# A change to a kernel

A Trainium2 kernel in Tile. Each change is traced through the code before it is run; then its result is given, and at the end why.

## The inputs

From the reference program:

~~~python
D_MODEL = 1024
BATCH = 1
SEQ = 256
DEPTH = 1
SSM_WIDTH = D_MODEL // 2
SSM_GROUP = 16
SSM_GROUPS = SSM_WIDTH // SSM_GROUP
SSM_STATE = 64
DT_MIN = 1e-3
DT_MAX = 1e-1
ATTN_HEADS = 8
HEAD_DIM = 64
ATTN_WIDTH = ATTN_HEADS * HEAD_DIM
MOBA_BLOCK = 256
MOBA_TOPK = 3
Q_CHUNK = 16
D_FF = 4 * D_MODEL
RMS_EPS = 1e-6
NEG_INF = -1e30
IN_COLS = SSM_WIDTH + 3 * ATTN_WIDTH + 2 * D_MODEL
kernel_name = "hybrid_s5_moba_gated_block"
_drawn_inputs = setup_inputs
def setup_inputs(seed: int = 0) -> dict:
    key = jax.random.key(seed)
    ks = jax.random.split(key, 24)
    f32 = jnp.float32
    def nrm(k, shape, scale):
        return jax.random.normal(k, shape, f32) * scale
    def gain(k):
        return 1.0 + 0.01 * jax.random.normal(k, (DEPTH, D_MODEL), f32)
    x = jax.random.normal(ks[0], (BATCH, SEQ, D_MODEL), f32)
    lam_re = -0.5 + 0.01 * jax.random.normal(ks[1], (DEPTH, SSM_GROUPS, SSM_STATE), f32)
    lam_im = (math.pi * jnp.arange(SSM_STATE, dtype=f32))[None, None, :] \
        + 0.01 * jax.random.normal(ks[2], (DEPTH, SSM_GROUPS, SSM_STATE), f32)
    log_dt = jax.random.uniform(ks[3], (DEPTH, SSM_GROUPS), f32,
                                minval=math.log(DT_MIN), maxval=math.log(DT_MAX))
    return {
        "x": x,
        "g_pre_mix": gain(ks[4]),
        "w_in": nrm(ks[5], (DEPTH, D_MODEL, IN_COLS), D_MODEL ** -0.5),
        "lam_re": lam_re,
        "lam_im": lam_im,
        "log_dt": log_dt,
        "b_re": nrm(ks[6], (DEPTH, SSM_GROUPS, SSM_STATE, SSM_GROUP), (2 * SSM_GROUP) ** -0.5),
        "b_im": nrm(ks[7], (DEPTH, SSM_GROUPS, SSM_STATE, SSM_GROUP), (2 * SSM_GROUP) ** -0.5),
        "c_re": nrm(ks[8], (DEPTH, SSM_GROUPS, SSM_GROUP, SSM_STATE), (2 * SSM_STATE) ** -0.5),
        "c_im": nrm(ks[9], (DEPTH, SSM_GROUPS, SSM_GROUP, SSM_STATE), (2 * SSM_STATE) ** -0.5),
        "d_skip": nrm(ks[10], (DEPTH, SSM_WIDTH), 1.0),
        "w_glu": nrm(ks[11], (DEPTH, SSM_WIDTH, SSM_WIDTH), SSM_WIDTH ** -0.5),
        "b_glu": nrm(ks[12], (DEPTH, SSM_WIDTH), 0.01),
        "w_branch_a": nrm(ks[13], (DEPTH, SSM_WIDTH, D_MODEL), SSM_WIDTH ** -0.5),
        "w_branch_b": nrm(ks[14], (DEPTH, ATTN_WIDTH, D_MODEL), ATTN_WIDTH ** -0.5),
        "w_out": nrm(ks[15], (DEPTH, D_MODEL, D_MODEL), D_MODEL ** -0.5),
        "g_post_mix": gain(ks[16]),
        "g_pre_ffn": gain(ks[17]),
        "w_ff1": nrm(ks[18], (DEPTH, D_MODEL, D_FF), D_MODEL ** -0.5),
        "w_ff2": nrm(ks[19], (DEPTH, D_FF, D_MODEL), D_FF ** -0.5),
        "g_post_ffn": gain(ks[20]),
    }
def setup_inputs(seed=0):
    import zlib
    import numpy as np
    out = dict(_drawn_inputs(seed))
    spreads = {}
    factors = {'g_pre_mix': 5.971,
     'lam_re': 200.0,
     'b_glu': 62.422,
     'g_post_mix': 200.0,
     'g_pre_ffn': 200.0,
     'g_post_ffn': 200.0,
     'lam_im': 35.56,
     'log_dt': 40.056,
     'b_re': 50.28,
     'b_im': 50.416,
     'c_re': 50.008,
     'c_im': 49.168}
    for name, (base, spread) in spreads.items():
        noise = np.random.default_rng([zlib.crc32(name.encode()), seed]).standard_normal(out[name].shape)
        drawn = base * np.exp(spread * noise) if base else spread * noise
        out[name] = __import__('jax').numpy.asarray(drawn.astype(out[name].dtype))
    for name, factor in factors.items():
        out[name] = (out[name] * factor).astype(out[name].dtype)
    return out
~~~

## The kernel

This version passes the check below.

~~~python
from contextlib import ExitStack
import numpy as np
import concourse.bass as bass
import concourse.tile as tile
from concourse import mybir
from concourse._compat import with_exitstack
F32 = mybir.dt.float32
F32R = mybir.dt.float32r
I32 = mybir.dt.int32
AF = mybir.ActivationFunctionType
ALU = mybir.AluOpType
AX = mybir.AxisListType
PSUM = bass.MemoryType.PSUM
P = 128
T = 256
D = 1024
KT = D // P
NI = 16
L = 4
NB = T // L
EPS = 1e-6
NEG = -1e30
MAGIC = 12582912.0
TWO_PI = 6.283185307179586
C1 = 6.28125
C2 = 0.0019350051879882812
C3 = 3.019916e-07
C23 = TWO_PI - C1
PI_IN = 3.1415925
HALVES = ((slice(0, 64), slice(0, 16)), (slice(64, 128), slice(16, 32)))
def bcast(t, n):
    return t.unsqueeze(2).to_broadcast([P, t.shape[1], n])
def interleave(*gens):
    gens = list(gens)
    while gens:
        for g in list(gens):
            if next(g, "end") == "end":
                gens.remove(g)
def pair_b(t):
    return t.unsqueeze(1).to_broadcast([P, 2, T])
class Background:
    def __init__(self):
        self.tasks = []
        self.now = 0
    def add(self, gen):
        self.tasks.append([gen, 0])
    def run(self, budget):
        self.now += 1
        for t in list(self.tasks):
            while budget > 0 and t[1] <= self.now:
                c = next(t[0], None)
                if c is None:
                    self.tasks.remove(t)
                    break
                if isinstance(c, tuple):
                    t[1] = self.now + c[1]
                else:
                    budget -= c
    def finish(self, gen):
        for t in list(self.tasks):
            if t[0] is gen:
                for _ in gen:
                    pass
                self.tasks.remove(t)
@with_exitstack
def tile_hybrid_block(ctx, tc, a, out, taps=None):
    nc = tc.nc
    ctx.enter_context(tc.manual_schedule())
    taps = taps or {}
    def tap(name, t):
        if name in taps:
            nc.sync.dma_start(out=taps[name], in_=t)
    const = ctx.enter_context(tc.tile_pool(name="const", bufs=1))
    wts = ctx.enter_context(tc.tile_pool(name="wts", bufs=1))
    small = ctx.enter_context(tc.tile_pool(name="small", bufs=2))
    ps_acc = ctx.enter_context(tc.tile_pool(name="ps_acc", bufs=4, space=PSUM))
    ps_aux = ctx.enter_context(tc.tile_pool(name="ps_aux", bufs=4, space=PSUM))
    def acc():
        t = ps_acc.tile([P, 2, T], F32, name="acc")
        return t
    def aux(shape=(P, 2, T)):
        t = ps_aux.tile(list(shape), F32, name="aux", tag="aux")
        return t
    W_IN = ("ssm", "k", "q", "v", "ga0", "ga1", "gb0", "gb1")
    srcs = {n: a["w_in"][c] for c, n in enumerate(W_IN)}
    srcs.update(glu=a["w_glu"], ba0=a["w_ba"][0], ba1=a["w_ba"][1], bb0=a["w_bb"][0], bb1=a["w_bb"][1],
                wo0=a["w_out"][0], wo1=a["w_out"][1])
    G = 8
    for g in range(G):
        srcs["ff1_%d" % g] = a["w_ff1"][g]
        srcs["ff2_%d" % g] = a["w_ff2"][g]
    order = list(W_IN) + ["bb0", "glu", "bb1", "ba0", "ba1", "wo0", "wo1", "ff1_0"]
    for g in range(1, G):
        order += ["ff1_%d" % g, "ff2_%d" % (g - 1)]
    order.append("ff2_%d" % (G - 1))
    pieces = []
    for n in order:
        flat = srcs[n].rearrange("p k n -> p (k n)")
        pieces += [flat[:, c:c + 1024] for c in range(0, flat.shape[1], 1024)]
    RAW, HL, BUDGET = 3, 5, 1.6
    raws, hls = [], []
    bg = Background()
    state = {"i": 0}
    def load(upto):
        while len(raws) < min(upto, len(pieces)):
            j = len(raws)
            raw = wts.tile([P, 1024], F32, name="w_raw", bufs=RAW)
            raws.append(raw)
            for c in ((0, 512), (512, 1024)) if j == 0 else ((0, 1024),):
                nc.sync.dma_start(out=raw[:, c[0]:c[1]], in_=pieces[j][:, c[0]:c[1]])
    def split_piece(upto):
        while len(hls) < min(upto, len(pieces)):
            j = len(hls)
            load(j + 1)
            hi, lo = hl_tiles()
            nc.scalar.activation(hi, raws[j], AF.Copy)
            nc.vector.tensor_sub(lo, raws[j], hi.bitcast(F32))
            load(j + 1 + RAW)
    def hl_tiles():
        hi = wts.tile([P, 1024], F32R, name="w_hi", bufs=HL)
        lo = wts.tile([P, 1024], F32R, name="w_lo", bufs=HL)
        hls.append((hi, lo))
        return hi, lo
    def split_half(j, h):
        hi, lo = hl_tiles() if h == 0 else hls[j]
        cs = slice(512 * h, 512 * h + 512)
        nc.scalar.activation(hi[:, cs], raws[j][:, cs], AF.Copy)
        nc.vector.tensor_sub(lo[:, cs], raws[j][:, cs], hi[:, cs].bitcast(F32))
    def piece(budget=BUDGET, ahead=3):
        i = state["i"]
        state["i"] += 1
        split_piece(i + 1 + ahead)
        bg.run(budget)
        return hls[i]
    def three(o, wh, wl, xh, xl, start, stop):
        nc.tensor.matmul(o, lhsT=wh, rhs=xh, start=start, stop=False)
        nc.tensor.matmul(o, lhsT=wh, rhs=xl, start=False, stop=False)
        nc.tensor.matmul(o, lhsT=wl, rhs=xh, start=False, stop=stop)
    def chunk(kts, xh, xl, get=acc, budget=BUDGET, tail=False):
        ps = [get(), get()]
        for kp in range(kts // 2):
            hi, lo = piece(budget)
            last = kp == kts // 2 - 1
            km = ([(k2, m) for m in range(4) for k2 in range(2)] if tail and last
                  else [(k2, m) for k2 in range(2) for m in range(4)])
            for k2, m in km:
                kt = 2 * kp + k2
                ws = slice(512 * k2 + P * m, 512 * k2 + P * m + P)
                three(ps[m // 2][:, m % 2, :], hi[:, ws], lo[:, ws], xh[:, kt, :], xl[:, kt, :],
                      start=(kt == 0 and m % 2 == 0), stop=(kt == kts - 1 and m % 2 == 1))
        return ps
    spar = const.tile([P, 3, NI], F32, name="spar")
    cols = const.tile([P, 36], F32, name="cols")
    shp = const.tile([P, 448], F32, name="shp")
    dsk = const.tile([32, NI, 32], F32, name="dsk")
    nc.scalar.dma_start(out=cols, in_=a["cols"])
    nc.scalar.dma_start(out=spar, in_=a["spar"])
    nc.gpsimd.dma_start(out=shp, in_=a["shp"])
    nc.gpsimd.dma_start(out=dsk, in_=a["dskip"])
    g_pre, g_post, g_pre_f, g_post_f = (cols[:, 8 * i:8 * i + 8] for i in range(4))
    b_glu = cols[:, 32:36]
    ident = shp[:, 0:128]
    mask = shp[:, 128:384]
    aidx = shp[:, 384:448]
    ones = const.tile([P, 2], F32, name="ones")
    nc.vector.memset(ones, 1.0)
    mhalf = const.tile([P, 2], F32, name="mhalf")
    nc.vector.memset(mhalf, -0.5)
    half_pi = const.tile([P, 1], F32, name="half_pi")
    nc.vector.memset(half_pi, 1.5707963267948966)
    warm = const.tile([P, 1], F32, name="warm")
    nc.scalar.activation(warm, half_pi, AF.Sin)
    def add_sums(ss, sq, first, last):
        for tt in range(2):
            nc.tensor.matmul(ss[:, tt:tt + 1], lhsT=sq[:, tt * P:(tt + 1) * P], rhs=ones[:, 0:1],
                             start=(first and tt == 0), stop=(last and tt == 1))
    def rstd_col(ss):
        ms = small.tile([P, 2], F32, name="ms")
        nc.vector.tensor_scalar(ms, ss, 1.0 / D, EPS, op0=ALU.mult, op1=ALU.add)
        rc = small.tile([P, 2], F32, name="rc", bufs=1)
        nc.gpsimd.tensor_tensor(rc, ms, mhalf, op=ALU.pow)
        return rc
    def rstd_rows(rc):
        pb = aux()
        for tt in range(2):
            nc.tensor.matmul(pb[:, 0, tt * P:(tt + 1) * P], lhsT=rc[:, tt:tt + 1].to_broadcast([P, P]),
                             rhs=ident, start=(tt == 0), stop=(tt == 1))
        return pb[:, 0, :]
    def split(hi, lo, src):
        nc.scalar.activation(hi, src, AF.Copy)
        nc.vector.tensor_sub(lo, src, hi.bitcast(F32))
    gates = ctx.enter_context(tc.tile_pool(name="gates", bufs=1))
    sg = [gates.tile([P, KT, T], F32, name="sg%d" % i) for i in range(2)]
    phase1 = ExitStack()
    qkv = phase1.enter_context(tc.tile_pool(name="qkv", bufs=1))
    qT = qkv.tile([P, 4, T], F32, name="qT")
    kT = qkv.tile([P, 4, T], F32, name="kT")
    v_tok = qkv.tile([P, 2, 512], F32, name="v_tok")
    u = qkv.tile([P, 4, L, NB], F32, name="u", tag="uv")
    xh = qkv.tile([P, KT, T], F32R, name="xh")
    xl = qkv.tile([P, KT, T], F32R, name="xl")
    att = Attention(nc, phase1.enter_context(tc.tile_pool(name="att", bufs=1)), mask, ident, aux)
    s5_pool = ExitStack()
    sp = s5_pool.enter_context(tc.tile_pool(name="s5", bufs=1))
    s5 = S5(nc, sp, aux, ident, aidx, half_pi, dsk, tap)
    s5.load(a["bc"])
    xT = sp.tile([P, KT, T], F32, name="xT", tag="Tl")
    nc.sync.dma_start(out=xT[:, 0, :], in_=a["x"][:, 0, :])
    load(1)
    nc.sync.dma_start(out=xT[:, 1, :], in_=a["x"][:, 1, :])
    for j in range(1, 4):
        nc.sync.dma_start(out=xT[:, 2 * j:2 * j + 2, :], in_=a["x"][:, 2 * j:2 * j + 2, :])
        load(j + 1 if j < 3 else 3)
    xw = sp.tile([P, 2, 2, T], F32, name="xw", tag="tA")
    xsum = xw[:, 0]
    def x_tile(kt):
        nc.scalar.activation(xh[:, kt, :], xT[:, kt, :], AF.Copy, scale=g_pre[:, kt:kt + 1])
        nc.vector.scalar_tensor_tensor(xl[:, kt, :], in0=xT[:, kt, :], scalar=g_pre[:, kt:kt + 1],
                                       in1=xh[:, kt, :].bitcast(F32), op0=ALU.mult, op1=ALU.subtract)
    def x_square(j):
        sq = xw[:, 1] if j else xsum
        x2 = xT[:, 2 * j:2 * j + 2, :]
        nc.gpsimd.tensor_tensor(sq, x2, x2, op=ALU.mult)
        if j:
            nc.gpsimd.tensor_tensor(xsum, xsum, sq, op=ALU.add)
    x_tile(0)
    split_half(0, 0)
    x_tile(1)
    split_half(0, 1)
    for j in range(4):
        x_square(j)
        s5.zero(j)
        if 0 < j < 3:
            x_tile(2 * j)
            x_tile(2 * j + 1)
            split_piece(j + 1)
        if j == 1:
            s5.exp_dt(spar)
    s5.angles()
    x_tile(6)
    x_tile(7)
    def x_norm():
        yield "lag", 3
        ss = aux((P, 2))
        for m in range(2):
            add_sums(ss, xsum[:, m, :], first=(m == 0), last=(m == 1))
        state["rs_c"] = rstd_col(ss)
        yield 0.1
    rs_b = small.tile([P, T], F32, name="rs_b", tag="rs_b", bufs=1)
    xn_task = x_norm()
    bg.add(xn_task)
    yv = {}
    def s5_first():
        s5.sines()
        yield "lag", 2
        s5.powers()
        yield "lag", 1
        s5.matrices()
        yield from s5.rotation(0)
    first_task = s5_first()
    bg.add(first_task)
    ps = chunk(KT, xh, xl)
    bg.finish(xn_task)
    rs_c = state["rs_c"]
    nc.scalar.activation(rs_b, rstd_rows(rs_c), AF.Copy)
    for m in range(4):
        nc.vector.tensor_tensor(u[:, m].rearrange("p b a -> p a b"),
                                ps[m // 2][:, m % 2, :].rearrange("p (a b) -> p a b", b=L),
                                rs_b.rearrange("p (a b) -> p a b", b=L), op=ALU.mult)
    tap("u", u)
    def s5_rest():
        bg.finish(first_task)
        for q in range(4):
            for be in range(4):
                nc.sync.dma_start(out=s5.U4[32 * be:32 * be + 32, q::4, :],
                                  in_=u[32 * q:32 * q + 32, :, 3 - be, :])
                if be % 2 and q < 2:
                    yield "lag", 1
        yield "lag", 1
        yield from s5.transposes(qkv.tile([P, 2, NI, 32], F32, name="B0", tag="uv"))
        yield from s5.states(0)
        yield from s5.rotation(1)
        yield from s5.local()
        yield from s5.outputs(0)
        yield from s5.states(1)
        yield from s5.outputs(1)
        yv["v"] = v = qkv.tile([P, 4, L, NB], F32, name="v", tag="uv")
        for b in range(4):
            for q in range(4):
                eng = nc.sync if q % 2 else nc.scalar
                eng.dma_start(out=v[32 * q:32 * q + 32, :, b, :], in_=s5.y[32 * b:32 * b + 32, q::4, :])
            yield 1.0
    s5_task = s5_rest()
    bg.add(s5_task)
    def evac(dst, ps):
        for j in range(2):
            nc.vector.tensor_tensor(dst[:, 2 * j:2 * j + 2, :], ps[j], pair_b(rs_b), op=ALU.mult)
    evac(kT, chunk(KT, xh, xl))
    evac(qT, chunk(KT, xh, xl))
    att_task = att.run(qT, kT, v_tok)
    bg.add(att_task)
    pv = [acc(), acc()]
    pvf = [t.rearrange("p a b -> p (a b)") for t in pv]
    for kp in range(4):
        hi, lo = piece()
        for k2 in range(2):
            kt = 2 * kp + k2
            ws = slice(512 * k2, 512 * k2 + 512)
            for tt in range(2):
                ts = slice(tt * P, tt * P + P)
                nc.tensor.matmul(pvf[tt], lhsT=xh[:, kt, ts], rhs=hi[:, ws], start=(kt == 0), stop=False)
                nc.tensor.matmul(pvf[tt], lhsT=xh[:, kt, ts], rhs=lo[:, ws], start=False, stop=False)
                nc.tensor.matmul(pvf[tt], lhsT=xl[:, kt, ts], rhs=hi[:, ws], start=False, stop=(kt == KT - 1))
    for tt in range(2):
        nc.scalar.activation(v_tok[:, tt, :], pvf[tt], AF.Copy, scale=rs_c[:, tt:tt + 1])
    def gate(g, c):
        ps = chunk(KT, xh, xl)
        for j in range(2):
            s = sg[g][:, 4 * c + 2 * j:4 * c + 2 * j + 2, :]
            nc.vector.tensor_tensor(s, ps[j], pair_b(rs_b), op=ALU.mult)
    def sigmoid(g, c):
        for j in range(2):
            s = sg[g][:, 4 * c + 2 * j:4 * c + 2 * j + 2, :]
            nc.scalar.activation(s, s, AF.Sigmoid)
    for g in range(2):
        for c in range(2):
            gate(g, c)
    bg.finish(s5_task)
    bg.finish(att_task)
    s5_pool.close()
    yb_h, yb_l = att.yb_h, att.yb_l
    v = yv["v"]
    tap("vT", v)
    mid = phase1.enter_context(tc.tile_pool(name="mid", bufs=1))
    v_h = mid.tile([P, 4, T], F32R, name="v_h")
    v_l = mid.tile([P, 4, T], F32R, name="v_l")
    ya_h = mid.tile([P, 4, T], F32R, name="ya_h")
    ya_l = mid.tile([P, 4, T], F32R, name="ya_l")
    mg_h = mid.tile([P, KT, T], F32R, name="mg_h")
    mg_l = mid.tile([P, KT, T], F32R, name="mg_l")
    vf = v.rearrange("p m b a -> p m (b a)")
    for j in range(2):
        js = slice(2 * j, 2 * j + 2)
        split(v_h[:, js, :], v_l[:, js, :], vf[:, js, :])
    def branch_b(c):
        pb = chunk(4, yb_h, yb_l)
        for j in range(2):
            s = sg[1][:, 4 * c + 2 * j:4 * c + 2 * j + 2, :]
            nc.vector.tensor_tensor(s, pb[j], s, op=ALU.mult)
    sigmoid(1, 0)
    branch_b(0)
    sigmoid(1, 1)
    ps = chunk(4, v_h, v_l)
    sigmoid(0, 0)
    sigmoid(0, 1)
    for m in range(4):
        sgl = mid.tile([P, L, NB], F32, name="sgl", bufs=2)
        nc.scalar.activation(sgl.rearrange("p b a -> p (b a)"), ps[m // 2][:, m % 2, :], AF.Sigmoid,
                             bias=b_glu[:, m:m + 1])
        nc.vector.tensor_tensor(sgl, sgl, v[:, m], op=ALU.mult)
        split(ya_h[:, m, :].rearrange("p (a b) -> p b a", b=L),
              ya_l[:, m, :].rearrange("p (a b) -> p b a", b=L), sgl)
    branch_b(1)
    for c in range(2):
        pa = chunk(4, ya_h, ya_l)
        for j in range(2):
            ms = slice(4 * c + 2 * j, 4 * c + 2 * j + 2)
            nc.vector.tensor_tensor(sg[0][:, ms, :], pa[j], sg[0][:, ms, :], op=ALU.mult)
            nc.vector.tensor_tensor(sg[0][:, ms, :], sg[0][:, ms, :], sg[1][:, ms, :], op=ALU.add)
            split(mg_h[:, ms, :], mg_l[:, ms, :], sg[0][:, ms, :])
    mix = sg[1]
    msum = small.tile([P, T], F32, name="msum", bufs=1)
    def square_sums(ss, m, src, dst, g, n=8):
        sq = small.tile([P, T], F32, name="sq1", bufs=3)
        nc.scalar.activation(sq, src, AF.Square)
        if dst is not None:
            nc.scalar.activation(dst, src, AF.Copy, scale=g[:, m:m + 1])
        if m == 0:
            nc.gpsimd.tensor_copy(msum, sq)
        elif m < 6:
            nc.gpsimd.tensor_tensor(msum, msum, sq, op=ALU.add)
        else:
            if m == 6:
                add_sums(ss, msum, first=True, last=False)
            add_sums(ss, sq, first=False, last=(m == 7))
    ss = None
    for c in range(2):
        ps = chunk(KT, mg_h, mg_l, tail=(c == 1))
        if c == 1:
            ss = aux((P, 2))
        for m in range(4):
            square_sums(ss, 4 * c + m, ps[m // 2][:, m % 2, :], mix[:, 4 * c + m, :], g_post)
    rm = rstd_rows(rstd_col(ss))
    phase1.close()
    ffn = ctx.enter_context(tc.tile_pool(name="ffn", bufs=1))
    xres = ffn.tile([P, KT, T], F32, name="xres")
    nc.sync.dma_start(out=xres, in_=a["x"])
    hf = ffn.tile([P, KT, T], F32, name="hf")
    h_h = ffn.tile([P, KT, T], F32R, name="h_h")
    h_l = ffn.tile([P, KT, T], F32R, name="h_l")
    for m in range(KT):
        nc.vector.tensor_tensor(mix[:, m, :], mix[:, m, :], rm, op=ALU.mult)
        eng = nc.gpsimd if m % 2 else nc.vector
        eng.tensor_tensor(hf[:, m, :], mix[:, m, :], xres[:, m, :], op=ALU.add)
        nc.scalar.activation(h_h[:, m, :], hf[:, m, :], AF.Copy, scale=g_pre_f[:, m:m + 1])
        nc.vector.scalar_tensor_tensor(h_l[:, m, :], in0=hf[:, m, :], scalar=g_pre_f[:, m:m + 1],
                                       in1=h_h[:, m, :].bitcast(F32), op0=ALU.mult, op1=ALU.subtract)
    po = [acc() for _ in range(4)]
    rh_b = small.tile([P, T], F32, name="rh_b", tag="rs_b", bufs=1)
    def ff1(g):
        ps = chunk(KT, h_h, h_l, get=aux)
        if g == 0:
            ss = aux((P, 2))
            for m in range(KT):
                square_sums(ss, m, hf[:, m, :], None, None)
            nc.scalar.activation(rh_b, rstd_rows(rstd_col(ss)), AF.Copy)
        f_h = ffn.tile([P, 4, T], F32R, name="f_h", bufs=2)
        f_l = ffn.tile([P, 4, T], F32R, name="f_l", bufs=2)
        for j in range(2):
            js = slice(2 * j, 2 * j + 2)
            r = ffn.tile([P, 2, T], F32, name="r", bufs=2)
            nc.vector.scalar_tensor_tensor(r, in0=ps[j], scalar=0.0, in1=pair_b(rh_b),
                                           op0=ALU.max, op1=ALU.mult)
            nc.scalar.activation(f_h[:, js, :], r, AF.Square)
            nc.gpsimd.tensor_tensor(r, r, r, op=ALU.mult)
            nc.vector.tensor_sub(f_l[:, js, :], r, f_h[:, js, :].bitcast(F32))
        return f_h, f_l
    def ff2(g, f_h, f_l):
        last = g == G - 1
        ws = [piece() for _ in range(4)] if last else None
        for k, m in ([(k, m) for m in range(8) for k in range(4)] if last
                     else [(k, m) for k in range(4) for m in range(8)]):
            if not last and m == 0:
                hi, lo = piece()
            elif last:
                hi, lo = ws[k]
            s = slice(P * m, P * m + P)
            three(po[m // 2][:, m % 2, :], hi[:, s], lo[:, s], f_h[:, k, :], f_l[:, k, :],
                  start=(g == 0 and k == 0 and m % 2 == 0), stop=(last and k == 3 and m % 2 == 1))
    prev = None
    for g in range(G):
        cur = ff1(g)
        if prev is not None:
            ff2(g - 1, *prev)
        prev = cur
    ff2(G - 1, *prev)
    fg = sg[0]
    ss = aux((P, 2))
    for m in range(KT):
        square_sums(ss, m, po[m // 2][:, m % 2, :], fg[:, m, :], g_post_f)
    rf = rstd_rows(rstd_col(ss))
    for m in range(KT):
        nc.vector.tensor_tensor(fg[:, m, :], fg[:, m, :], rf, op=ALU.mult)
        eng = nc.gpsimd if m % 2 else nc.vector
        eng.tensor_tensor(fg[:, m, :], fg[:, m, :], hf[:, m, :], op=ALU.add)
        if m % 2:
            nc.sync.dma_start(out=out[:, m - 1:m + 1, :], in_=fg[:, m - 1:m + 1, :])
class S5:
    def __init__(self, nc, sp, aux, ident, aidx, half_pi, dsk, tap):
        self.nc, self.sp, self.aux, self.ident, self.aidx, self.tap = nc, sp, aux, ident, aidx, tap
        self.half_pi, self.dsk = half_pi, dsk
        self.U4 = sp.tile([P, NI, NB], F32, name="U4")
        self.bc = sp.tile([P, 4, NI, 16], F32, name="bc", tag="bcy")
        self.B4 = [sp.tile([P, NI, 4, 32], F32, name="B4%d" % j) for j in range(2)]
        self.CA = [sp.tile([P, NI, 5, 32], F32, name="CA%d" % j) for j in range(2)]
        self.cnt = 0
    def zero(self, part):
        self.nc.gpsimd.memset((self.B4 + self.CA)[part], 0.0)
    def load(self, bc):
        self.nc.gpsimd.dma_start(out=self.bc, in_=bc)
    def sm(self, dt=F32):
        self.cnt += 1
        t = self.sp.tile([P, NI], dt, name="sm%d" % self.cnt)
        return t
    def ts(self, o, i, s1, s2, o0, o1):
        self.nc.vector.tensor_scalar(o, i, s1, s2, op0=o0, op1=o1)
    def tt(self, o, x, y, op, eng=None):
        (eng or self.nc.vector).tensor_tensor(o, x, y, op=op)
    def stt(self, o, x, c, y, o0, o1):
        self.nc.vector.scalar_tensor_tensor(o, in0=x, scalar=c, in1=y, op0=o0, op1=o1)
    def exp(self, o, x):
        sm, ts, tt, stt = self.sm, self.ts, self.tt, self.stt
        xc, n, r, p, h, s1, s2 = sm(), sm(), sm(), sm(), sm(), sm(I32), sm(I32)
        yield ts(xc, x, -104.0, 89.0, ALU.max, ALU.min)
        yield ts(n, xc, 1.4426950408889634, MAGIC, ALU.mult, ALU.add)
        yield ts(n, n, MAGIC, None, ALU.subtract, ALU.bypass)
        yield stt(r, n, -0.693359375, xc, ALU.mult, ALU.add)
        yield ts(h, n, 0.5, MAGIC, ALU.mult, ALU.add)
        yield stt(r, n, 2.12194440e-4, r, ALU.mult, ALU.add)
        yield ts(h, h, MAGIC, None, ALU.subtract, ALU.bypass)
        yield ts(p, r, 1.0 / 5040, None, ALU.mult, ALU.bypass)
        yield tt(n, n, h, ALU.subtract)
        yield stt(p, p, 1.0 / 720, r, ALU.add, ALU.mult)
        yield ts(s1, h, 127.0, 8388608.0, ALU.add, ALU.mult)
        yield stt(p, p, 1.0 / 120, r, ALU.add, ALU.mult)
        yield ts(s2, n, 127.0, 8388608.0, ALU.add, ALU.mult)
        for c in (1.0 / 24, 1.0 / 6, 0.5, 1.0):
            yield stt(p, p, c, r, ALU.add, ALU.mult)
        yield stt(o, p, 1.0, s1.bitcast(F32), ALU.add, ALU.mult)
        yield tt(o, o, s2.bitcast(F32), ALU.mult)
    def exp_dt(self, spar):
        self.lr, self.li, ldt = spar[:, 0, :], spar[:, 1, :], spar[:, 2, :]
        self.den, t0 = self.sm(), self.sm()
        self.dt = self.sm()
        def den():
            yield self.tt(self.den, self.lr, self.lr, ALU.mult)
            yield self.tt(t0, self.li, self.li, ALU.mult)
            yield self.tt(self.den, self.den, t0, ALU.add)
            yield self.nc.vector.reciprocal(self.den, self.den)
        interleave(self.exp(self.dt, ldt), den())
    def angles(self):
        sm, ts, tt, stt = self.sm, self.ts, self.tt, self.stt
        x, th, k, self.ph, self.mag = sm(), sm(), sm(), sm(), sm()
        psi, kk, self.hi, self.lo, self.r4 = sm(), sm(), sm(), sm(), sm()
        ph, hi = self.ph, self.hi
        def reduce():
            yield ts(k, th, 1.0 / TWO_PI, MAGIC, ALU.mult, ALU.add)
            yield ts(k, k, MAGIC, None, ALU.subtract, ALU.bypass)
            yield stt(ph, k, -C1, th, ALU.mult, ALU.add)
            yield stt(ph, k, -C2, ph, ALU.mult, ALU.add)
            yield stt(ph, k, -C3, ph, ALU.mult, ALU.add)
            yield ts(ph, ph, PI_IN, -PI_IN, ALU.min, ALU.max)
            yield ts(kk, ph, 4.0 / TWO_PI, MAGIC, ALU.mult, ALU.add)
            yield ts(kk, kk, MAGIC, None, ALU.subtract, ALU.bypass)
            yield ts(psi, ph, 4.0, None, ALU.mult, ALU.bypass)
            yield stt(psi, kk, -C1, psi, ALU.mult, ALU.add)
            yield stt(psi, kk, -C23, psi, ALU.mult, ALU.add)
            yield ts(hi, psi, 12288.0, None, ALU.add, ALU.bypass)
            yield ts(hi, hi, 12288.0, None, ALU.subtract, ALU.bypass)
            yield tt(self.lo, psi, hi, ALU.subtract)
        tt(th, self.li, self.dt, ALU.mult)
        tt(x, self.lr, self.dt, ALU.mult)
        interleave(reduce(), self.exp(self.mag, x))
        tt(self.r4, self.mag, self.mag, ALU.mult)
        tt(self.r4, self.r4, self.r4, ALU.mult)
    def sines(self):
        nc, sm = self.nc, self.sm
        self.sh, self.ch, ab = sm(), sm(), sm()
        nc.scalar.activation(self.sh, self.ph, AF.Sin, scale=0.5)
        nc.scalar.activation(ab, self.ph, AF.Abs)
        nc.scalar.activation(self.ch, ab, AF.Sin, scale=-0.5, bias=self.half_pi)
    def powers(self):
        sm, ts, tt, stt = self.sm, self.ts, self.tt, self.stt
        self.are = are = self.sp.tile([P, 5, NI], F32, name="are")
        self.aim = aim = self.sp.tile([P, 5, NI], F32, name="aim")
        cs, sn = sm(), sm()
        nr, t0, t1, cre, cim = sm(), sm(), sm(), sm(), sm()
        lr, li, den = self.lr, self.li, self.den
        stt(cs, self.sh, -2.0, self.sh, ALU.mult, ALU.mult)
        stt(sn, self.sh, 2.0, self.ch, ALU.mult, ALU.mult)
        stt(are[:, 1], cs, 1.0, self.mag, ALU.add, ALU.mult)
        tt(aim[:, 1], self.mag, sn, ALU.mult)
        def coef():
            yield ts(nr, are[:, 1], -1.0, None, ALU.add, ALU.bypass)
            yield tt(t1, aim[:, 1], li, ALU.mult)
            yield tt(cre, nr, lr, ALU.mult)
            yield tt(cim, aim[:, 1], lr, ALU.mult)
            yield tt(cre, cre, t1, ALU.add)
            yield tt(t0, nr, li, ALU.mult)
            yield tt(cre, cre, den, ALU.mult)
            yield tt(cim, cim, t0, ALU.subtract)
            yield tt(cim, cim, den, ALU.mult)
        def power(d):
            x0, x1 = d // 2, d - d // 2
            t2, t3, t4, t5 = sm(), sm(), sm(), sm()
            yield tt(t2, are[:, x0], are[:, x1], ALU.mult)
            yield tt(t3, aim[:, x0], aim[:, x1], ALU.mult)
            yield tt(t4, are[:, x0], aim[:, x1], ALU.mult)
            yield tt(t5, aim[:, x0], are[:, x1], ALU.mult)
            yield tt(are[:, d], t2, t3, ALU.subtract)
            yield tt(aim[:, d], t4, t5, ALU.add)
        interleave(coef(), power(2))
        interleave(power(3), power(4))
        self.cre, self.cim = cre, cim
    def matrices(self):
        nc, sp, tt = self.nc, self.sp, self.tt
        G = nc.gpsimd
        are, aim, cre, cim, B4, CA = self.are, self.aim, self.cre, self.cim, self.B4, self.CA
        br, bi, cr, ci = (self.bc[:, j] for j in range(4))
        w1 = sp.tile([P, 4, NI, 16], F32, name="w1", tag="tC")
        bbr, bbi, p0, p1 = (w1[:, j] for j in range(4))
        for d, x, y, op in ((bbr, br, bi, ALU.subtract), (bbi, bi, br, ALU.add)):
            tt(p0, x, bcast(cre, 16), ALU.mult, G)
            tt(p1, y, bcast(cim, 16), ALU.mult, G)
            tt(d, p0, p1, op, G)
        for be in (1, 2, 3):
            for j, x, y, op in ((0, bbr, bbi, ALU.subtract), (1, bbi, bbr, ALU.add)):
                tt(p0, x, bcast(are[:, be], 16), ALU.mult, G)
                tt(p1, y, bcast(aim[:, be], 16), ALU.mult, G)
                for pp, cc in HALVES:
                    tt(B4[j][pp, :, be, cc], p0[pp], p1[pp], op, G)
        nci = ci
        nc.scalar.activation(nci, ci, AF.Copy, scale=-1.0)
        for d in (1, 2, 3, 4):
            for j, x, y, op in ((0, are, aim, ALU.add), (1, aim, are, ALU.subtract)):
                tt(p0, cr, bcast(x[:, d], 16), ALU.mult, G)
                tt(p1, nci, bcast(y[:, d], 16), ALU.mult, G)
                for pp, cc in HALVES:
                    if j:
                        tt(CA[1][pp, :, d, cc], p1[pp], p0[pp], op, G)
                    else:
                        tt(CA[0][pp, :, d, cc], p0[pp], p1[pp], op, G)
        self.first = (bbr, bbi, cr, nci)
    def transposes(self, B0):
        nc, B4, CA = self.nc, self.B4, self.CA
        for t, src in zip((B4[0], B4[1], CA[0], CA[1]), self.first):
            for pp, cc in HALVES:
                nc.scalar.activation(t[pp, :, 0, cc], src[pp], AF.Copy)
        self.B0 = [B0[:, j] for j in range(2)]
        for j in range(2):
            nc.scalar.activation(self.B0[j], B4[j][:, :, 0, :], AF.Copy)
        self.y = self.sp.tile([P, NI, NB], F32, name="y", tag="bcy")
        yield "lag", 1
        self.B4T = B4T = [t.rearrange("p i b c -> p i (b c)") for t in B4]
        for i4 in range(4):
            for j in range(2):
                tp = self.aux((P, 4, P))
                for i in range(4):
                    nc.tensor.transpose(tp[:, i, :], B4T[j][:, 4 * i4 + i, :], self.ident)
                nc.scalar.activation(B4T[j][:, 4 * i4:4 * i4 + 4, :], tp, AF.Copy)
            yield 0.6
        self.tap("B4T0", B4T[0])
    def local(self):
        nc, CA = self.nc, self.CA
        self.Tl = Tl = self.sp.tile([P, NI, 4, 32], F32, name="Tl", tag="Tl")
        nc.gpsimd.memset(Tl, 0.0)
        pt = self.aux((P, 4, P))
        for ct in range(4):
            for j in range(3):
                for q in range(4):
                    ii = 4 * ct + q
                    o = pt[32 * q:32 * q + 32, ct, :]
                    if j < 2:
                        nc.tensor.matmul(o, lhsT=self.B0[j][:, ii, :],
                                         rhs=CA[j][:, ii, 0:4, :].rearrange("p d c -> p (d c)"),
                                         start=(ct == 0 and j == 0), stop=False)
                    else:
                        nc.tensor.matmul(o[:, 0:32], lhsT=self.ident[0:32, 0:32], rhs=self.dsk[:, ii, :],
                                         start=False, stop=(ct == 3))
        yield "lag", 1
        pt4 = pt.rearrange("p t (d c) -> p t d c", c=32)
        for q in range(4):
            for be in range(4):
                nc.scalar.activation(Tl[32 * be:32 * be + 32, q::4, 3 - be:4, :],
                                     pt4[32 * q:32 * q + 32, :, 0:1 + be, :], AF.Copy)
            yield 0.5
    def rotation(self, hf):
        nc, sp, ts = self.nc, self.sp, self.ts
        V, G = nc.vector, nc.gpsimd
        H = NI // 2
        hi, lo, r4 = (t[:, hf * H:hf * H + H] for t in (self.hi, self.lo, self.r4))
        ab3 = self.aidx.unsqueeze(1).to_broadcast([P, H, NB])
        Er, Ei, R = (sp.tile([P, H, NB], F32, name=n) for n in ("Er", "Ei", "R"))
        self.E = Er, Ei, R
        wA = sp.tile([P, 2, H, NB], F32, name="wA", tag="tA")
        wB = sp.tile([P, 2, H, NB], F32, name="wB", tag="tB")
        ang, rnd, alo = wA[:, 0], wA[:, 1], wB[:, 0]
        V.tensor_tensor(alo, ab3, bcast(lo, NB), op=ALU.mult)
        V.tensor_tensor(ang, ab3, bcast(hi, NB), op=ALU.mult)
        yield 1.2
        V.tensor_tensor(rnd, ang, alo, op=ALU.add)
        ts(rnd, rnd, 1.0 / TWO_PI, MAGIC, ALU.mult, ALU.add)
        ts(rnd, rnd, MAGIC, None, ALU.subtract, ALU.bypass)
        yield 1.2
        V.scalar_tensor_tensor(ang, in0=rnd, scalar=-C1, in1=ang, op0=ALU.mult, op1=ALU.add)
        V.scalar_tensor_tensor(ang, in0=rnd, scalar=-C23, in1=ang, op0=ALU.mult, op1=ALU.add)
        yield 1.2
        V.tensor_tensor(ang, ang, alo, op=ALU.add)
        ts(ang, ang, PI_IN, -PI_IN, ALU.min, ALU.max)
        V.memset(R, 0.0)
        V.tensor_copy(R[:, :, 1:], bcast(r4, NB - 1))
        yield "lag", 1
        nc.scalar.activation(Ei, ang, AF.Sin)
        nc.scalar.activation(ang, ang, AF.Abs)
        nc.scalar.activation(Er, ang, AF.Sin, scale=-1.0, bias=self.half_pi)
        yield 0.1
    def states(self, hf):
        nc, sp, aux, U4 = self.nc, self.sp, self.aux, self.U4
        V = nc.vector
        G = nc.gpsimd if hf else nc.vector
        H = NI // 2
        S = [aux((P, H, NB)), aux((P, H, NB))]
        for j in range(2):
            for i in range(H):
                nc.tensor.matmul(S[j][:, i, :], lhsT=self.B4T[j][:, hf * H + i, :], rhs=U4[:, hf * H + i, :],
                                 start=(i == 0), stop=(i == H - 1))
        yield "lag", 1
        er, ei, R = self.E
        wt, pt, zt = (sp.tile([P, 2, H, NB], F32, name="wpz" + n, tag="t" + n) for n in "ABC")
        w, p, z = ([t[:, j] for j in range(2)] for t in (wt, pt, zt))
        V.tensor_tensor(w[0], S[0], er, op=ALU.mult)
        V.tensor_tensor(p[0], S[1], ei, op=ALU.mult)
        G.tensor_tensor(w[0], w[0], p[0], op=ALU.add)
        yield 1.2 if hf else 1.8
        V.tensor_tensor(w[1], S[1], er, op=ALU.mult)
        V.tensor_tensor(p[1], S[0], ei, op=ALU.mult)
        G.tensor_tensor(w[1], w[1], p[1], op=ALU.subtract)
        yield ("lag", 1) if hf else 1.8
        for j in range(2):
            V.tensor_tensor_scan(z[j].rearrange("p i a -> p (i a)"), R.rearrange("p i a -> p (i a)"),
                                 w[j].rearrange("p i a -> p (i a)"), 0.0, op0=ALU.mult, op1=ALU.add)
        yield 1.3
        self.X = X = [sp.tile([P, H, NB + 1], F32, name="X%d" % j) for j in range(2)]
        for j in range(2):
            V.memset(X[j][:, :, 0:1], 0.0)
        V.tensor_tensor(w[0], z[0], er, op=ALU.mult)
        V.tensor_tensor(p[0], z[1], ei, op=ALU.mult)
        G.tensor_tensor(X[0][:, :, 1:], w[0], p[0], op=ALU.subtract)
        yield 1.2 if hf else 1.8
        V.tensor_tensor(w[1], z[1], er, op=ALU.mult)
        V.tensor_tensor(p[1], z[0], ei, op=ALU.mult)
        G.tensor_tensor(X[1][:, :, 1:], w[1], p[1], op=ALU.add)
        yield ("lag", 2) if hf else 1.8
        self.tap("X%d" % hf, X[0])
    def outputs(self, hf):
        nc, CA, U4 = self.nc, self.CA, self.U4
        H = NI // 2
        py = self.aux((P, H, NB))
        for i in range(H):
            ii = hf * H + i
            nc.tensor.matmul(py[:, i, :], lhsT=self.Tl[:, ii].rearrange("p b c -> p (b c)"), rhs=U4[:, ii, :],
                             start=(i == 0), stop=False)
        for i in range(H):
            ii = hf * H + i
            for j in range(2):
                nc.tensor.matmul(py[:, i, :], lhsT=CA[j][:, ii, 1:5, :].rearrange("p d c -> p (d c)"),
                                 rhs=self.X[j][:, i, 0:NB], start=False, stop=(i == H - 1 and j == 1))
        nc.scalar.activation(self.y[:, hf * H:hf * H + H, :], py, AF.Gelu_apprx_tanh)
        yield 0.3
class Attention:
    def __init__(self, nc, pool, mask, ident, aux):
        self.nc, self.pool, self.aux, self.ident = nc, pool, aux, ident
        self.mask = (mask[:, P:2 * P], mask)
        self.prob = [pool.tile([P, 4, n], F32, name="prob%d" % i) for i, n in enumerate((P, T))]
        self.pT0 = pool.tile([P, 4, T], F32, name="pT0")
        self.pT1 = pool.tile([P, 4, P], F32, name="pT1")
        self.mx = [pool.tile([P, 4], F32, name="mx%d" % i) for i in range(2)]
        self.sm = [pool.tile([P, 4], F32, name="sm%d" % i) for i in range(2)]
        self.yb_h = pool.tile([P, 4, T], F32R, name="yb_h")
        self.yb_l = pool.tile([P, 4, T], F32R, name="yb_l")
    def scores(self, g, qt):
        nc, n = self.nc, (P, T)[qt]
        sc = [self.aux((P, 2, n)), self.aux((P, 2, n))]
        for e in range(2):
            for par in range(2):
                rows = slice(64 * par, 64 * par + 64)
                nc.tensor.matmul(sc[par][:, e, :], lhsT=self.qT[rows, 2 * g + e, qt * P:qt * P + P],
                                 rhs=self.kT[rows, 2 * g + e, 0:n], start=(e == 0), stop=(e == 1))
        return sc
    def mask_max(self, qt, sc):
        for h in range(4):
            self.nc.vector.tensor_tensor_reduce(
                out=self.prob[qt][:, h, :], in0=sc[h % 2][:, h // 2, :], in1=self.mask[qt], scale=-0.125,
                scalar=3e38, op0=ALU.add, op1=ALU.min, accum_out=self.mx[qt][:, h:h + 1])
    def exp(self, qt):
        for h in range(4):
            p = self.prob[qt][:, h, :]
            self.nc.scalar.activation(p, p, AF.Exp, scale=-1.0, bias=self.mx[qt][:, h:h + 1],
                                      accum_out=self.sm[qt][:, h:h + 1])
    def norm(self, qt):
        self.nc.vector.reciprocal(self.sm[qt], self.sm[qt])
        for h in range(4):
            p = self.prob[qt][:, h, :]
            self.nc.scalar.activation(p, p, AF.Copy, scale=self.sm[qt][:, h:h + 1])
    def transposes(self):
        nc, (p0, p1) = self.nc, self.prob
        for f in range(2):
            tp = self.aux((P, 2, T))
            for e in range(2):
                h = 2 * f + e
                nc.tensor.transpose(tp[:, e, 0:P], p0[:, h, :], self.ident)
                nc.tensor.transpose(tp[:, e, P:T], p1[:, h, 0:P], self.ident)
            nc.scalar.activation(self.pT0[:, 2 * f:2 * f + 2, :], tp, AF.Copy)
        tp = self.aux((P, 4, P))
        for h in range(4):
            nc.tensor.transpose(tp[:, h, :], p1[:, h, P:T], self.ident)
        nc.scalar.activation(self.pT1, tp, AF.Copy)
    def values(self, g, v_tok):
        nc = self.nc
        yp = self.aux((P, 2, T))
        for e in range(2):
            for kt, pT, qs in ((0, self.pT0, slice(0, T)), (1, self.pT1, slice(P, T))):
                for par in range(2):
                    h = 2 * e + par
                    hc = slice(64 * (4 * g + h), 64 * (4 * g + h) + 64)
                    nc.tensor.matmul(yp[64 * par:64 * par + 64, e, qs], lhsT=v_tok[:, kt, hc], rhs=pT[:, h, :],
                                     start=(e == 0 and kt == 0), stop=(e == 1 and kt == 1))
        gs = slice(2 * g, 2 * g + 2)
        nc.scalar.activation(self.yb_h[:, gs, :], yp, AF.Copy)
        nc.vector.tensor_sub(self.yb_l[:, gs, :], yp, self.yb_h[:, gs, :].bitcast(F32))
    def run(self, qT, kT, v_tok):
        self.qT, self.kT = qT, kT
        yield "lag", 1
        for g in range(2):
            sc = self.scores(g, 0)
            yield "lag", 1
            if g:
                self.values(g - 1, v_tok)
            self.mask_max(0, sc)
            sc = self.scores(g, 1)
            yield "lag", 1
            self.exp(0)
            self.mask_max(1, sc)
            yield "lag", 1
            self.norm(0)
            self.exp(1)
            yield "lag", 1
            self.norm(1)
            yield "lag", 1
            self.transposes()
        yield "lag", 1
        self.values(1, v_tok)
def _layout(i):
    f = {k: np.asarray(v)[0] for k, v in i.items()}
    def kxn(w, n):
        k, c = w.shape
        return np.ascontiguousarray(w.reshape(k // P, P, c // n, n).transpose(2, 1, 0, 3))
    def col(v):
        return v.reshape(-1, P).T
    def states(b):
        return b.reshape(NI, P, *b.shape[2:]).swapaxes(0, 1)
    w_in = kxn(f["w_in"], 512)[[0, 2, 1, 3, 4, 5, 6, 7]]
    ldt = np.repeat(f["log_dt"][:, None], 64, axis=1)
    spar = np.stack([states(f["lam_re"]), states(f["lam_im"]), states(ldt)], axis=1)
    bc = np.stack([states(f["b_re"]), states(f["b_im"]),
                   states(f["c_re"].swapaxes(1, 2)), states(f["c_im"].swapaxes(1, 2))], axis=1)
    dskip = np.zeros((32, NI, 32), np.float32)
    for c in range(32):
        dskip[c, :, c] = f["d_skip"].reshape(NI, 32)[:, c]
    shp = np.zeros((P, 448), np.float32)
    shp[:, 0:128] = np.eye(P)
    shp[:, 256:384] = np.where(np.arange(P)[None, :] <= np.arange(P)[:, None], 0.0, NEG)
    shp[:, 384:448] = np.arange(NB)[None, :]
    return {
        "x": np.ascontiguousarray(f["x"].T.reshape(KT, P, T).swapaxes(0, 1)),
        "cols": np.ascontiguousarray(np.concatenate(
            [col(f[k]) for k in ("g_pre_mix", "g_post_mix", "g_pre_ffn", "g_post_ffn", "b_glu")], axis=1)),
        "shp": shp,
        "spar": np.ascontiguousarray(spar),
        "bc": np.ascontiguousarray(bc),
        "dskip": dskip,
        "w_in": w_in,
        "w_glu": kxn(f["w_glu"], 512)[0],
        "w_ba": kxn(f["w_branch_a"], 512),
        "w_bb": kxn(f["w_branch_b"], 512),
        "w_out": kxn(f["w_out"], 512),
        "w_ff1": kxn(f["w_ff1"], 512),
        "w_ff2": np.ascontiguousarray(f["w_ff2"].reshape(8, 4, P, D).swapaxes(1, 2)),
    }
def kernel(**inputs):
    import concourse.bacc as _bacc
    from concourse.bass_utils import run_bass_kernel_spmd as _run
    arrays = {"in_%s_dram" % k: v for k, v in _layout(inputs).items()}
    nc = _bacc.Bacc("TRN2", target_bir_lowering=False, num_devices=1)
    aps = {k[3:-5]: nc.dram_tensor(k, v.shape, mybir.dt.from_np(v.dtype), kind="ExternalInput").ap()
           for k, v in arrays.items()}
    out = nc.dram_tensor("out_0_dram", (P, KT, T), F32, kind="ExternalOutput").ap()
    with tile.TileContext(nc) as tc:
        tile_hybrid_block(tc, aps, out)
    r = _run(nc, [arrays], core_ids=[0])
    got = np.asarray(r.results[0]["out_0_dram"])
    return np.ascontiguousarray(got.swapaxes(0, 1).reshape(D, T).T)[None]
~~~

## The check

Each version is built for the chip and then run in the instruction-level simulator with its race detector on. The run must end, and the outputs must be finite and agree with the reference within bounds. A version can fail by a data race, a semaphore race, a deadlock, NaN or inf, wrong values, a read of memory that it has not written, or a refusal by the build. The simulator fills memory that was never written with NaN and refuses most reads of bytes that still belong to an earlier tile. Tile gives a tile its slot at its first write; tiles of one tag take their slots in the order in which the code first writes them, while other ready work may be reordered; a deadlock over slots is found when the kernel is built.

## Change 1, to the kernel above

~~~diff
--- before.py
+++ after.py
@@ -47,7 +47,9 @@
     def run(self, budget):
         self.now += 1
         for t in list(self.tasks):
-            while budget > 0 and t[1] <= self.now:
+            first = True
+            while (budget > 0 or first) and t[1] <= self.now:
+                first = False
                 c = next(t[0], None)
                 if c is None:
                     self.tasks.remove(t)
@@ -255,7 +257,7 @@
         yield "lag", 2
         s5.powers()
         yield "lag", 1
-        s5.matrices()
+        yield from s5.matrices(sp.tile([P, 2, NI, 32], F32, name="B0", tag="Tl"))
         yield from s5.rotation(0)
     first_task = s5_first()
     bg.add(first_task)
@@ -277,7 +279,7 @@
                 if be % 2 and q < 2:
                     yield "lag", 1
         yield "lag", 1
-        yield from s5.transposes(qkv.tile([P, 2, NI, 32], F32, name="B0", tag="uv"))
+        yield from s5.transposes()
         yield from s5.states(0)
         yield from s5.rotation(1)
         yield from s5.local()
@@ -572,7 +574,7 @@
         interleave(coef(), power(2))
         interleave(power(3), power(4))
         self.cre, self.cim = cre, cim
-    def matrices(self):
+    def matrices(self, B0):
         nc, sp, tt = self.nc, self.sp, self.tt
         G = nc.gpsimd
         are, aim, cre, cim, B4, CA = self.are, self.aim, self.cre, self.cim, self.B4, self.CA
@@ -583,14 +585,23 @@
             tt(p0, x, bcast(cre, 16), ALU.mult, G)
             tt(p1, y, bcast(cim, 16), ALU.mult, G)
             tt(d, p0, p1, op, G)
+        nci = ci
+        nc.scalar.activation(nci, ci, AF.Copy, scale=-1.0)
+        for pp, cc in HALVES:
+            for j, src in ((0, cr), (1, nci)):
+                nc.scalar.activation(CA[j][pp, :, 0, cc], src[pp], AF.Copy)
+        yield "lag", 2
+        self.B0 = [B0[:, j] for j in range(2)]
+        for j, src in ((0, bbr), (1, bbi)):
+            for pp, cc in HALVES:
+                nc.scalar.activation(B4[j][pp, :, 0, cc], src[pp], AF.Copy)
+            nc.scalar.activation(self.B0[j], B4[j][:, :, 0, :], AF.Copy)
         for be in (1, 2, 3):
             for j, x, y, op in ((0, bbr, bbi, ALU.subtract), (1, bbi, bbr, ALU.add)):
                 tt(p0, x, bcast(are[:, be], 16), ALU.mult, G)
                 tt(p1, y, bcast(aim[:, be], 16), ALU.mult, G)
                 for pp, cc in HALVES:
                     tt(B4[j][pp, :, be, cc], p0[pp], p1[pp], op, G)
-        nci = ci
-        nc.scalar.activation(nci, ci, AF.Copy, scale=-1.0)
         for d in (1, 2, 3, 4):
             for j, x, y, op in ((0, are, aim, ALU.add), (1, aim, are, ALU.subtract)):
                 tt(p0, cr, bcast(x[:, d], 16), ALU.mult, G)
@@ -600,17 +611,9 @@
                         tt(CA[1][pp, :, d, cc], p1[pp], p0[pp], op, G)
                     else:
                         tt(CA[0][pp, :, d, cc], p0[pp], p1[pp], op, G)
-        self.first = (bbr, bbi, cr, nci)
-    def transposes(self, B0):
-        nc, B4, CA = self.nc, self.B4, self.CA
-        for t, src in zip((B4[0], B4[1], CA[0], CA[1]), self.first):
-            for pp, cc in HALVES:
-                nc.scalar.activation(t[pp, :, 0, cc], src[pp], AF.Copy)
-        self.B0 = [B0[:, j] for j in range(2)]
-        for j in range(2):
-            nc.scalar.activation(self.B0[j], B4[j][:, :, 0, :], AF.Copy)
+    def transposes(self):
+        nc, B4 = self.nc, self.B4
         self.y = self.sp.tile([P, NI, NB], F32, name="y", tag="bcy")
-        yield "lag", 1
         self.B4T = B4T = [t.rearrange("p i b c -> p i (b c)") for t in B4]
         for i4 in range(4):
             for j in range(2):
@@ -622,8 +625,6 @@
         self.tap("B4T0", B4T[0])
     def local(self):
         nc, CA = self.nc, self.CA
-        self.Tl = Tl = self.sp.tile([P, NI, 4, 32], F32, name="Tl", tag="Tl")
-        nc.gpsimd.memset(Tl, 0.0)
         pt = self.aux((P, 4, P))
         for ct in range(4):
             for j in range(3):
@@ -637,6 +638,8 @@
                     else:
                         nc.tensor.matmul(o[:, 0:32], lhsT=self.ident[0:32, 0:32], rhs=self.dsk[:, ii, :],
                                          start=False, stop=(ct == 3))
+        self.Tl = Tl = self.sp.tile([P, NI, 4, 32], F32, name="Tl", tag="Tl")
+        nc.vector.memset(Tl, 0.0)
         yield "lag", 1
         pt4 = pt.rearrange("p t (d c) -> p t d c", c=32)
         for q in range(4):
~~~

### Trace

1. The diff, hunk by hunk.
- `Background.run`: each task gets one step per call whatever `budget` is. This moves the program position of `att_task`, so it moves its writes of tag "aux" (PSUM, 4 slots of one 2 KiB bank).
- `s5_first`: `matrices` becomes a generator and takes B0 under tag "Tl" of pool `s5`.
- `s5_rest`: `transposes()` loses B0, so tag "uv" holds only u and v.
- `matrices`: nci, CA block 0, B4 block 0 and B0 are written here, after a new `yield "lag", 2`.
- `transposes`: the copies and one lag are gone.
- `local`: Tl is created after the `pt` matmuls, and its memset moves from GpSimd to VectorE.

2. Tag "Tl" now runs xT (8x256x4 = 8 KiB), B0 (2x16x32x4 = 4 KiB), Tl (8 KiB), so its size stays 8 KiB. xT's last readers, `x_tile(7)` and `x_square(3)`, are written before the first `chunk`. B0's last readers are the `lhsT=self.B0[j][:, ii, :]` matmuls. Is Tl written before them? No: `nc.vector.memset(Tl, 0.0)` follows the whole `ct` loop. The chain is ordered.

3. Is B0 fully written? `nc.scalar.activation(self.B0[j], B4[j][:, :, 0, :], AF.Copy)` writes all 16x32 columns. The off-half columns of B4 come from `s5.zero(j)`, which zeroes B4[0], B4[1], CA[0], CA[1] before the first chunk. bbr and bbi are finished above the copies, and the later loops overwrite only p0 and p1. CA block 0 gets cr and nci, as `self.first` gave. The values are the same, and `self.first` has no remaining reader.

4. y shares tag "bcy" with bc. bc's last readers are the `d` loop of `matrices`, run by `bg.finish(first_task)` at the latest, ahead of the first write of y in `outputs(0)`. That is in order. The VectorE memset targets SBUF, which is legal, and the ScalarE copies into Tl follow it as a tracked dependency.

5. First trips of `run`, with `now` counted per `piece`.
- Piece 1: `x_norm` lags to 4; `sines`, lag to 3.
- Piece 3: `powers`, lag to 4.
- Piece 4: `x_norm` ends; `matrices` runs to its lag, to 6. Thus xsum is read before rotation's wA (tag "tA") is written.
- Piece 5: first_task is not due; s5_task starts, and `bg.finish(first_task)` drains it. That generator is suspended, not running, so the drain is legal.

6. s5_task, middle trips (budget 1.6). Pieces 5 to 8 issue two DMAs each; piece 9 issues the rest and lags to 10. Piece 10: transposes i4 = 0, 1, 2 (1.0, 0.4, -0.2). Piece 11: i4 = 3, then the matmuls of `states(0)`, lag to 12. Piece 12: w[0], 1.8. Piece 13: w[1], 1.8, where S is last read. Piece 14: scan and X[0]. Piece 15: X[1]. Piece 16: rotation(1), two steps. Piece 17: third step, then lag to 18. Piece 18: 0.1, then `local`'s matmuls, lag to 19. Piece 19: four steps of 0.5 (1.1, 0.6, 0.1, -0.4), which read all of pt. Piece 20: `outputs(0)` (0.3), then `states(1)` writes two S tiles and lags to 21.

7. att_task is added after piece 12. With the `first` step it advances every piece. Piece 13: initial lag. 14: `scores(0, 0)`. 15: mask_max and `scores(0, 1)`. 16: exp(0) and mask_max(1). 17: norm(0) and exp(1). 18: norm(1). 19: `transposes`, then `scores(1, 0)`, lag to 20. 20: `self.values(g - 1, v_tok)`, then `self.mask_max(0, sc)`. v_tok is written after piece 16, so that read is of written data.

8. How many aux tiles are live in piece 20? The two sc tiles of `scores(1, 0)` were written in piece 19 and still await mask_max. s5_task stands first in the list, so py is written and evacuated, and then `S = [aux((P, H, NB)), aux((P, H, NB))]` is written; S is read only from piece 21. That makes 2 + 2 = 4, all slots of `ps_aux` (`bufs=4`). `values` then writes `yp = self.aux((P, 2, T))`: a fifth.

9. Can a slot come free for yp? S's readers are written a piece later. sc's reader is `self.mask_max(0, sc)` on VectorE, written after `values`, whose last line is `nc.vector.tensor_sub(self.yb_l[:, gs, :], yp, ...)`, also VectorE. In written order, yp's matmul waits for mask_max, mask_max is behind tensor_sub, and tensor_sub waits for yp. The Trainium skill says the VectorE queue is strict FIFO. This closes a cycle, unless mask_max, which does not depend on yp, may be emitted ahead of `values`. The kernel enters `tc.manual_schedule()`, whose body is not printed; its name points to written order.

10. Did the earlier version meet this crowd? With the old budget rule att_task first ran at piece 18. At piece 21 `states(1)` met `scores(0, 0)` with g = 0, where `values` is not called, so the count stopped at 4. S was read in piece 22, before g = 1. The count of 5 is new.

11. Other aux moments in the new order: piece 11's S is read by piece 13, before any sc; piece 19 has pt read before `transposes`; `values(1)` meets no live sc. None exceeds four.

12. Weighing: data, tags, shapes and space hold up. The fault is the fifth live aux tile in piece 20, brought by the guaranteed step and the removed lag. It is fixed by the code's own counting, not by timing. The forecast is a cycle over PSUM slots, found when the kernel is built; the doubt is whether the scheduler may lift mask_max over `values`.

Verdict before the run: it deadlocks (chance of passing: 27 in 100).

### Result

The version deadlocked.

~~~text
DeadlockException: Deadlock detected!
Tile w_raw_1336 (needed by I-1337, InstDMACopy from kernel.py::112) is waiting for a slot of tag 'w_raw' (without tag= or offset=, a tile's tag is its name) of pool 'wts' (bufs=3); all of that tag's slots are held by w_raw_1078, w_raw_1167, w_raw_1237.
Tile aux_1283 (needed by I-1284, InstMatmult from kernel.py::789) is waiting for a slot of tag 'aux' (without tag= or offset=, a tile's tag is its name) of pool 'ps_aux' (bufs=4); all of that tag's slots are held by aux_1203, aux_1204, aux_1265, aux_1266.
If the tiles on a line above must be live at the same time, raise bufs= for their tag or give some of them another tag.
  line 861, in kernel: with tile.TileContext(nc) as tc:
~~~

## Trying a fix

Steps 8 and 9 found it: aux_1203 and aux_1204 are the sc pair, aux_1265 and aux_1266 are S, and aux_1283 is yp, 17 numbers after aux_1266. w_raw_1336 likely waits downstream. Reading sc before yp is written frees slots; PSUM has no bank to spare.

~~~diff
--- before.py
+++ after.py
@@ -798,7 +798,7 @@
             sc = self.scores(g, 0)
             yield "lag", 1
+            self.mask_max(0, sc)
             if g:
                 self.values(g - 1, v_tok)
-            self.mask_max(0, sc)
             sc = self.scores(g, 1)
             yield "lag", 1
~~~

mask_max(0, sc) needs only earlier matmuls and frees two slots. yp takes one and is evacuated before scores(g, 1) needs two; with S that makes four. S is read first in piece 21. prob[0] is rewritten only after the transposes that read it, and values reads pT0 and pT1, so the data are unchanged. py, pt and the last transposes stay within four. The remaining risk is an unseen race or another crowded tag. Chance of passing: 90 in 100.

The patched version passed the check.

The patched version passed (not run on a chip), so the order of `mask_max` and `values` was the whole fault in this check, and the `w_raw` wait went with it. That supports the try's "likely" without proving it alone. The patch cures the fault and keeps the change whole. It changes one order: the `tensor_sub` of `values` no longer stands ahead of `mask_max` in VectorE's queue.

## Why change 1 failed

When all slots of a tag are held, a new tile closes a cycle if every reader that could free a slot stands, in the order of the queues, behind work on the new tile. The rule comes from the slot message and the Trainium skill's strict FIFO on VectorE. Before the change, the old budget rule kept `att_task` back, so `states(1)` met only score tiles of g = 0, where `values` is not called.

On a chip. The build stops while the instructions are being ordered, so no program exists and nothing reaches a chip.

The trace in hindsight. The forecast was right. Steps 8 and 9 decided it, and both hold. One sentence of step 1 is false: `nci` and CA block 0 are written before the new `yield "lag", 2`, and only B4 block 0 and B0 after it. The forecast does not rest on it.

Step 10's earlier schedule recounts: `scores(0, 0)` in piece 19, `states(1)` in 21, both S reads in 22.

Step 9 rested partly on the unprinted body of `tc.manual_schedule()`. The failing build settles that doubt: `mask_max` was not lifted over `values`. The pass of the patched version, which only swaps these two, bears it out. The `w_raw` wait was not predicted. The trace named no second fault, and the patched version showed none.

To carry over. When a change to a budget or lag moves when background tasks write their tiles, recount the live tiles of a shared PSUM tag piece by piece. Where the tag is full, check that a reader that frees a slot does not wait behind work on the new tile.
